# A change to a kernel

A Trainium2 kernel in raw Bass. Each change is traced through the code before it is run; then its result is given, and at the end why.

## The inputs

From the reference program:

~~~python
D_MODEL = 1024
BATCH = 1
SEQ = 256
DEPTH = 2
GRID_W = 64
CTX_LEN = 256
N_EVEN = (DEPTH + 1) // 2
N_ODD = DEPTH // 2
MIX_WIDTH = D_MODEL
DA_HEADS = 4
DA_DK = 64
DA_DV = 2 * DA_DK
MLA_HEADS = 4
MLA_NOPE = 128
MLA_ROPE = 64
MLA_V = 128
MLA_Q_LORA = 256
MLA_KV_LORA = 128
EV_IN = 3 * DA_HEADS * 2 * DA_DK + MLA_Q_LORA + MLA_KV_LORA + MLA_ROPE
NA_HEADS = 16
NA_DH = 64
NA_KH = 8
NA_KW = 16
D_FF = -(-8 * D_MODEL // (3 * 256)) * 256
ROPE_THETA = 10000.0
Q_BLOCK = 128
EPS = 1e-6
NEG_INF = -1e30
CHUNK = 64
PE_DIM = 256
M_HEADS = 4
M_DK = 256
M_DV = 256
M_QK = M_HEADS * M_DK
M_V = M_HEADS * M_DV
CONV_K = 4
R_HEADS = 4
R_DK = 256
R_DV = 512
R_QK = R_HEADS * R_DK
R_V = R_HEADS * R_DV
ROPE_BASE = 10000.0
D_FF_2 = 4 * D_MODEL
IN_SIZES = (M_QK, M_QK, M_V, M_V, M_HEADS, M_HEADS, R_QK, R_QK, R_V, R_V, D_MODEL, D_MODEL)
N_IN = M_QK * 2 + M_V * 2 + M_HEADS * 2 + R_QK * 2 + R_V * 2 + D_MODEL * 2
F_GATE_OFFSET = M_QK * 2 + M_V * 2 + M_HEADS
def setup_inputs(seed=0):
    out = dict(first_inputs(seed))
    for name, value in second_inputs(seed + 1).items():
        if name != "x":
            out[name + "_2"] = value
    return out
def setup_inputs(seed=0):
    import zlib
    import numpy as np
    out = dict(_drawn_inputs(seed))
    spreads = {}
    factors = {'da_q_g': 5.784,
     'da_k_g': 5.042,
     'da_lq1': 200.0,
     'da_lk1': 3.212,
     'da_lq2': 3.305,
     'mla_q_a_g': 8.0,
     'mla_kv_a_g': 5.48,
     'mla_q_g': 8.0,
     'mla_k_g': 8.0,
     'mla_kr_g': 8.0,
     'na_q_g': 8.0,
     'na_k_g': 8.0,
     'na_rpb': 5.832,
     'conv_b_2': 8.0,
     'm_norm_g_2': 3.234,
     'r_norm_g_2': 3.182,
     'b_ff2_2': 3.392,
     'norm3_g_2': 21.02,
     'b_ff1_2': 3.148}
    for name, (base, spread) in spreads.items():
        noise = np.random.default_rng([zlib.crc32(name.encode()), seed]).standard_normal(out[name].shape)
        drawn = base * np.exp(spread * noise) if base else spread * noise
        out[name] = __import__('jax').numpy.asarray(drawn.astype(out[name].dtype))
    for name, factor in factors.items():
        out[name] = (out[name] * factor).astype(out[name].dtype)
    return out
~~~

## The kernel

This version passes the check below. Parts that the changes do not touch are left out, as marked.

~~~python
from contextlib import ExitStack
import numpy as np
import concourse.bass as bass
from concourse import mybir
ALU = mybir.AluOpType
ACT = mybir.ActivationFunctionType
F32 = mybir.dt.float32
F32R = mybir.dt.float32r
AX_X = mybir.AxisListType.X
P = 128
D = 1024
KD = D // P
# ... lines 13 to 15 left out
DA_H, DA_DK, DA_DV = 4, 64, 128
ML_H, ML_NOPE, ML_ROPE, ML_V = 4, 128, 64, 128
ML_QL, ML_KVL = 256, 128
ML_QK = ML_NOPE + ML_ROPE
EV_IN = 3 * DA_H * 2 * DA_DK + ML_QL + ML_KVL + ML_ROPE
# ... lines 21 to 26 left out
R_H = 4
QK_SCALE = 1.0 / 16.0
NEG = -1e30
NC_ = 512
# ... lines 31 to 37 stand in the diff
REL_W = 2 * GRID_W - 1
COLS = [("cond", 2 * KD), ("mix_g", 2 * KD), ("ffn_g", 2 * KD), ("n1", 2 * KD), ("n2", 2 * KD), ("n3", 2 * KD),
# ... lines 40 to 46 stand in the diff
    for name, n in items:
        out[name] = (at, at + n)
        at += n
    return out, at
def tables():
    s, n = spans(TABS)
    t = np.zeros((P, n), np.float32)
# ... lines 54 to 59 stand in the diff
    ang = np.stack([(tok // GRID_W).astype(np.float32)[:, None] * inv,
                    (tok % GRID_W).astype(np.float32)[:, None] * inv], 1).astype(np.float32)
    by_tile = ang.reshape(TX, P, 2, half // 2).transpose(1, 0, 2, 3)
    put("cos", np.cos(by_tile))
    put("sin", np.sin(by_tile))
# ... lines 65 to 82 left out
        self.sem, self.name, self.plan, self.count = sem, name, plan, 0
    def now(self, *step, by=1):
        self.count += by
        self.plan[(self.name, step)] = self.count
        return self.sem, by
    def after(self, *step):
        return self.sem, self.plan.get((self.name, step), 1)
    def alias(self, *step):
        self.plan[(self.name, step)] = self.count
# ... lines 92 to 122 left out
def build_program(nc, plan, ins, out):
    x_d, ctx_d, chunks_d, cols_d, rows_d, tabs_d, modb_d, rel_d, brows_d, bgate_d, wgate_d, nrows_d, pT_d = ins
    ctx = ExitStack()
    with ctx:
        def sb(name, shape):
            return ctx.enter_context(nc.sbuf_tensor(name, shape, F32))
        def ev(name):
            return Event(ctx.enter_context(nc.semaphore(name)), name, plan)
# ... lines 131 to 150 left out
        X = place("X", 4 * D)[0][:, :].rearrange("p (t d) -> p t d", t=4)
# ... lines 152 to 154 left out
        SCR = place("SCR", 2048)[0]
        colt = place("colt", ncols)[0]
        rowt = place("rowt", nrows)[0]
        gt = rowt[0:4, 0:1280].rearrange("p (a t) -> p a t", a=5)
        tabt = place("tabt", ntabs)[0]
        wgate = place("wgate", 128)[0]
        wgh = place("wgate_hi", 128, F32R)[0]
        wgl = place("wgate_lo", 128, F32R)[0]
        pT = place("pT", 512)[0]
        bias_ = place("bias_ring", 2 * NC_)[0]
# ... lines 165 to 167 left out
        stat = place("stat", 216)[0]
        small = place("small", 64)[0]
# ... lines 170 to 173 left out
        ring = raw_[:, :].rearrange("p (s n) -> p s n", s=RING)
        w_hi = whi_[:, :].rearrange("p (s n) -> p s n", s=HI_RING)
        w_lo = wlo_[:, :].rearrange("p (s n) -> p s n", s=RING)
        PS = ctx.enter_context(nc.psum_tensor("PS", [P, 8, 512], F32))
        def col(name):
            return colt[:, cs[name][0]:cs[name][1]]
        def row(name):
            return rowt[:, rs[name][0]:rs[name][1]]
        def tab(name, parts=P):
            return tabt[0:parts, ts[name][0]:ts[name][1]]
        ident = tab("ident")
        def pair_of(t, n, k):
            return tuple(a[:, 0:k * n].rearrange("p (k t) -> p k t", k=k) for a in t)
        hT = {4: pair_of((xhi_, xlo_), 512, KD), 2: pair_of((xhi_, xlo_), 256, KD)}
# ... lines 188 to 190 left out
        z0 = big(0, 4 * EV_IN).rearrange("p (t c) -> p t c", t=4)
# ... lines 192 to 207 left out
        nk_ = big(2048, 4096).rearrange("p (t c) -> p t c", t=4)
        v["nv"] = big(6144, 4096).rearrange("p (t c) -> p t c", t=4)
        v["nqT"] = big(10240, 2048).rearrange("p (h t) -> p h t", h=8)
        v["nkT"] = free_a[:, :].rearrange("p (h t) -> p h t", h=8)
# ... lines 212 to 217 stand in the diff
        rg = big(0, 4096).rearrange("p (t c) -> p t c", t=2)
        conv_ins = [big(4096 + 1040 * i, 1036).rearrange("p (s t) -> p s t", s=4) for i in range(2)]
        rqkT = big(4096, 4096).rearrange("p (c t) -> p c t", c=16)
        rv = big(8192, 4096).rearrange("p (t c) -> p t c", t=2)
# ... lines 222 to 226 left out
        ymT = pair_of((bigr(4096, 2048), bigr(6144, 2048)), 256, 8)
        yrT = pair_of((bigr(0, 4096), bigr(8192, 4096)), 256, 16)
        merged = SCR[:, :].rearrange("p (t c) -> p t c", t=2)
        ffT = {l: pair_of((bigr(0, k * n), bigr(k * n, k * n)), n, k) for l, n, k in ((0, 512, 8), (1, 256, 22))}
# ... lines 231 to 236 stand in the diff
        bias_in = [ev(f"bias_in{i}") for i in range(2)]
        hi_ready, lo_ready = ev("hi_ready"), ev("lo_ready")
        shifted, pT_ready, wgate_ready = ev("shifted"), ev("pT_ready"), ev("wgate_ready")
        out_done = ev("out_done")
        vec_chain, act_chain = ev("vec_chain"), ev("act_chain")
        projected = ev("projected")
        stored = ev("stored")
        acted = ev("acted")
        turned = ev("turned")
        copied_v, copied_s = ev("copied_v"), ev("copied_s")
        x_ready, sums_ready, root_ready, normed = ev("x_ready"), ev("sums_ready"), ev("root_ready"), ev("normed")
        cond_ready, mod_rows, mod_turned = ev("cond_ready"), ev("mod_rows"), ev("mod_turned")
        mod_stored, mod_ready = ev("mod_stored"), ev("mod_ready")
        gate_diag, gates_bc = ev("gate_diag"), ev("gates_bc")
        lam_logit, lam_exp = ev("lam_logit"), ev("lam_exp")
        const_ready = ev("const_ready")
# ... lines 253 to 275 left out
                add(("mix", l), 8, tiles, parts(hT[4]), kind=("mod", 0))
# ... lines 277 to 303 left out
        def _(pe):
            reader = {}
            state = {"c": 0, "b": 0}
            split = []
            def claim(*banks):
                for b in banks:
                    if b in reader:
                        pe.wait_ge(*reader.pop(b))
            def take_raw(st, l):
                c = state["c"]
                state["c"] += 1
                plan.setdefault(("first chunk", st, l), c)
                pe.wait_ge(*w_in[c % RING].after(c))
                return c, ring[:, c % RING, :].rearrange("p (k n) -> p k n", k=KC)
            def take_chunk(st, l, k_tiles=KC):
# ... lines 319 to 328 stand in the diff
                mm.then_inc(*projected.now(st, l, j, g))
                plan[("last chunk", st, l, j)] = c
            def product(o, lhs, rhs, start, stop, group=False):
                more = dict(skip_group_check=True) if group else {}
                pe.matmul(o, lhs[0], rhs[0], start=start, stop=False, **more)
                pe.matmul(o, lhs[0], rhs[1], start=False, stop=False, **more)
# ... lines 335 to 341 stand in the diff
                        state["b"] += 1
                    for kg in range(-(-k_tiles // KC)):
                        if need and j == n0:
                            pe.wait_ge(*need(kg))
                        c, w = take_chunk(st, l)
                        for g in range(groups):
                            pair = (j * groups + g) % 2
                            if kg == 0:
                                claim(2 * pair, 2 * pair + 1)
                            for t in range(2):
                                for kt in range(KC * kg, min(KC * kg + KC, k_tiles)):
                                    mm = product(PS[:, 2 * pair + t, :], lhs(kt, 2 * g + t),
                                                 [a[:, kt - KC * kg, :] for a in w], kt == 0, kt == k_tiles - 1)
                            if kg == (k_tiles - 1) // KC:
                                ends(mm, c, st, l, j, g)
                                reader[2 * pair] = reader[2 * pair + 1] = freed.after(st, l, j, g)
# ... lines 358 to 363 stand in the diff
                        if need and j == n0:
                            pe.wait_ge(*need(kg))
                        c, w = take_chunk(st, l)
                        for g in range(groups):
                            pair = (j * groups + g) % 2
                            if kg == 0:
                                claim(2 * pair, 2 * pair + 1)
                            for s in range(4):
                                for kt in range(KC * kg, KC * kg + KC):
                                    mm = product(PS[:, 2 * pair + s // 2, (s % 2) * 256:(s % 2) * 256 + 256],
# ... lines 374 to 382 left out
            def turn(key, nb, tiles, src, width=P, ready=None):
                kind = copies[key][4]
                for b in range(nb):
                    claim(4 + b % 4)
                    for t in range(tiles):
                        if ready and b == 0:
                            pe.wait_ge(*ready(t))
                        mm = pe.transpose(PS[0:width, 4 + b % 4, t * P:(t + 1) * P], src(b, t), ident)
# ... lines 391 to 403 left out
            def norm(key, tiles):
                turn(key, KD, tiles, lambda b, t: xn[:, t, b * P:(b + 1) * P], ready=lambda t: normed.after(key, t))
                return copied(key)
            def attend(ph):
                us = units[ph]
                probT = probsT[ph].rearrange("p (b k) -> p b k", b=2)
                def scores(u):
# ... lines 411 to 414 left out
                    for i, mats in enumerate(d["scores"]):
                        for m, (a, b) in enumerate(mats):
                            mm = pe.matmul(PS[:, s + i, 0:d["nk"]], a, b, start=m == 0, stop=m == len(mats) - 1)
# ... lines 418 to 420 left out
                def turn_probs(u):
# ... lines 422 to 424 left out
                    for j in range(us[u]["nk"] // P):
                        keys = slice(j * P, (j + 1) * P)
                        if ph == "na":
                            mm = pe.matmul(PS[:, b, keys], probs[ph][:, slot, 0, keys], diag[:, u % 2, :],
                                           start=True, stop=True)
                        else:
                            prob = mix4[:, u % 2, :] if ph == "da" else probs[ph][:, slot, 0, :]
                            mm = pe.transpose(PS[:, b, keys], prob[:, keys], ident)
                    mm.then_inc(*probs_turned.now(ph, u))
                    reader[b] = probsT_ready.after(ph, u)
                def values(u):
# ... lines 436 to 440 left out
                    for j in range(n):
                        pT_, val = probT[:, u % 2, j * P:(j + 1) * P], d["value"][j]
                        lhs, rhs = (val, pT_) if ph == "na" else (pT_, val)
                        mm = pe.matmul(PS[:, b, 0:P], lhs, rhs, start=j == 0, stop=j == n - 1)
                    mm.then_inc(*attended.now(ph, u))
# ... lines 446 to 448 left out
                for u in range(len(us)):
                    if u + 2 < len(us):
                        scores(u + 2)
                    if u >= 1:
# ... lines 453 to 487 stand in the diff
                    pe.wait_ge(*gate_diag.after(l, n))
                    claim(b)
                    pe.matmul(PS[:, b, :], tab("ones"), G[:, n * 512:(n + 1) * 512],
                              start=True, stop=True).then_inc(*gates_bc.now(l, n))
                    reader[b] = acted.after("gates", l, n)
            def even_attention():
# ... lines 494 to 507 left out
                for st, first, k_tiles, width in (("uq", 0, 2, 384), ("ukv", 2, 1, 512)):
                    c, w = take_chunk(st, 0, 1)
                    for t in range(4):
                        pair = t % 2
                        claim(2 * pair, 2 * pair + 1)
                        for half in range(2):
                            for kt in range(k_tiles):
                                at = kt * 2 * width + half * width
                                mm = product(PS[:, 2 * pair + half, 0:width], tokens(cT)(first + kt, t),
# ... lines 517 to 529 left out
            def swiglu(l, tiles):
                g = tiles // 2
                need = norm(("ffn", l), tiles)
                n0 = 0
                for part, n in enumerate(FF_PARTS[l]):
                    project_feat("ffn_in", l, n, hT[tiles], g, n0=n0, need=need)
                    project_tok("ffn_out", l, 2, 2 * n, tokens(ffT[l]), g, n0=2 * part,
# ... lines 537 to 545 stand in the diff
            swiglu(0, 4)
            need = norm(("mix", 1), 4)
            project_tok("od_q", 1, 2, KD, tokens(hT[4]), 1, need=need)
            project_tok("od_kv", 1, 4, KD, tokens(hT[4]), 2)
# ... lines 550 to 558 left out
            def scores_pair(l, kind, h, qkT):
                b = 4 if kind == "m" else 4 + h % 2
                claim(b)
                for s in range(2):
                    cols = slice(0, 256) if s == 0 else slice(256, 384)
                    for j in range(2):
                        mm = pe.matmul(PS[:, b, cols], qkT[:, 8 + 2 * h + j, s * P:(s + 1) * P],
# ... lines 566 to 573 left out
            def values_pair(l, kind, h, val, dv):
# ... lines 575 to 577 left out
                for t in range(2):
                    blocks = [pb[:, 0:128]] if t == 0 else [pb[:, 128:256], pb[:, 256:384]]
                    for s, lhs in enumerate(blocks):
                        mm = pe.matmul(PS[:, 6 + t, 0:dv], lhs, val[:, s, h * dv:(h + 1) * dv],
# ... lines 582 to 588 left out
            for l in range(2):
# ... lines 590 to 637 left out
                for part in range(2):
                    project_feat("ff1", l, 4, hT[2], freed=ff_acted, n0=4 * part, need=need)
                    need = None
                    for nb in range(2):
# ... lines 642 to 644 left out
                        for kg in range(4):
# ... lines 646 to 650 left out
                            for t in range(2):
                                for kt in range(KC * kg, KC * kg + KC):
                                    mm = product(PS[:, 4 + 2 * nb + t, :], tokens(ff2T)(kt, t),
# ... lines 654 to 661 left out
                need = norm(("n3", l), 2)
# ... lines 663 to 665 left out
                for j in range(2):
                    claim(2 * j, 2 * j + 1)
                    for t in range(2):
                        for kt in range(2):
                            at = kt * 256 + t * P
                            mm = product(PS[:, 2 * j + t, :], [a[:, at:at + P] for a in pT2],
# ... lines 672 to 674 left out
                used(c)
            plan["split chunks"] = split
        @block.sync
        def _(sp):
            def first(st, l):
# ... lines 680 to 693 stand in the diff
                    sp.wait_ge(*projected.after("used", c - RING))
                if c == first("w_out", 1) + AHEAD:
                    for part in range(2):
                        if part == 0:
                            sp.wait_ge(*projected.after("od_kv", 1, 3, 1))
                        else:
                            sp.wait_ge(*turned.after("nak", 7))
                            sp.wait_ge(*copied_v.after("nak", 6))
                            sp.wait_ge(*copied_s.after("nak", 7))
                        heads = slice(part * 8, part * 8 + 8)
                        for t in range(TX):
                            for half in range(2):
                                row0 = NA_KH - 1 - (2 * t + half)
                                src = rel_d[:, heads, row0:row0 + NA_ROWS, :].rearrange("q h i c -> q h (i c)")
                                sp.dma_start(v["rel"][part][64 * half:64 * half + 64, t], src
                                             ).then_inc(*rel_in[part].now(by=16))
# ... lines 710 to 717 left out
                if ("bias", c - 2) in plan:
                    b = plan[("bias", c - 2)]
                    if b >= 2:
                        sp.wait_ge(*stored.after("bias", b - 2))
                    sp.dma_start(bias_ring[:, b % 2, :], brows_d[b:b + 1, :].partition_broadcast(P)
                                 ).then_inc(*bias_in[b % 2].now(b, by=16))
            sp.wait_ge(*x_ready.after("out"))
            sp.dma_start(out, xn[:, 0:2, :]).then_inc(*out_done.now(by=16))
            sp.wait_ge(out_done.sem, out_done.count)
        @block.gpsimd
        def _(pool):
            def diagonals(l):
                pool.wait_ge(*(mod_ready.after(0) if l == 0 else x_ready.after("ffn_out", 0)))
                for n, (kind, who, half) in enumerate(gate_list(l)):
                    k = kind * 8 + 4 * half
                    columns = modc[l][:, k:k + 4, who:who + 1].to_broadcast([P, 4, P])
# ... lines 734 to 763 stand in the diff
                    src = PS[0:width, 4 + b % 4, 0:tiles * P]
                    if kind == "plain":
                        if b % 2:
                            act.wait_ge(*turned.after(key, b))
                            act.activation(dst(b), src, ACT.Copy).then_inc(*copied_s.now(key, b))
                    elif kind == "parts":
                        act.wait_ge(*turned.after(key, b))
                        act.activation(dst(b)[0], src, ACT.Copy).then_inc(*copied_s.now(key, b))
                    elif kind[0] == "gain":
                        act.wait_ge(*turned.after(key, b))
                        act.activation(dst(b)[0], src, ACT.Copy, scale=gain_of(key, b)).then_inc(*copied_s.now(key, b))
                    else:
                        act.wait_ge(*shifted.after(key, b))
                        act.activation(dst(b)[0], SCR[:, 512 * (b % 4):512 * (b % 4) + tiles * P],
                                       ACT.Copy).then_inc(*copied_s.now(key, b))
            def norm(key, tiles, st=None, l=None, j0=0):
                for half in range(2):
                    if st:
                        split_for(st, l, j0 + half)
                    for t in range(tiles):
                        if st:
                            act.wait_ge(*x_ready.after(st, l, j0 + half, t // 2, t % 2))
                        cols = slice(512 * half, 512 * half + 512)
                        at = 12 * half + t
                        junk = xn[:, t, cols] if key == ("mix", 0) else SCR[:, 0:512]
                        link(act.activation(junk, X[:, t, cols], ACT.Square, accum_out=stat[:, at:at + 1]))
                        if half == 1:
                            link(act.activation(stat[:, 4 + t:5 + t], stat[:, 12 + t:13 + t], ACT.Sqrt,
                                                bias=stat[:, 16 + t:17 + t], scale=1.0 / D), root_ready, key, t)
                    if half == 0:
                        link(act.activation(stat[:, 16:16 + tiles], stat[:, 0:tiles], ACT.Identity, bias=eps,
                                            scale=1.0 / D))
                        act.activation(stat[:, 20:21], stat[:, 16:17], ACT.Sqrt)
                if key not in ("out", ("mix", 0)):
                    copy_turned(key)
# ... lines 799 to 802 left out
            def attend(ph):
# ... lines 804 to 815 left out
                def copy_probs(u):
                    act.wait_ge(*probs_turned.after(ph, u))
                    act.activation(probT[:, u % 2, 0:us[u]["nk"]], PS[:, attention_banks(ph, u)[1], 0:us[u]["nk"]],
                                   ACT.Copy).then_inc(*probsT_ready.now(ph, u))
# ... lines 820 to 825 left out
            def gates(l):
                for n in range(len(gate_list(l))):
                    act.wait_ge(*gates_bc.after(l, n))
                    act.activation(G[:, n * 512:(n + 1) * 512], PS[:, 5 + n % 3, :],
                                   ACT.Copy).then_inc(*acted.now("gates", l, n))
            def modulation(l, j0, n):
                for j in range(j0, j0 + n):
# ... lines 833 to 839 stand in the diff
                for j in range(11):
                    for g in range(tiles // 2):
                        pair = (j * (tiles // 2) + g) % 2
                        split_for("ffn_in", l, j)
                        act.wait_ge(*projected.after("ffn_in", l, j, g))
                        if j * (tiles // 2) + g >= 2:
                            jj, gg = divmod(j * (tiles // 2) + g - 2, tiles // 2)
                            act.wait_ge(*stored.after("hidden", l, jj, gg))
# ... lines 848 to 864 stand in the diff
            copy_turned("daq")
            copy_turned("dak")
            attend("da")
            root("cq", 4, 256)
# ... lines 869 to 875 left out
            modulation(1, 7, 2)
            root("mlak", 16, 128)
            modulation(1, 9, 1)
            copy_turned("qn")
# ... lines 880 to 886 stand in the diff
            swiglu(0, 4)
            norm(("mix", 1), 4, "ffn_out", 0, 4)
            split_for("od_q", 1, 1)
            root("naq", 32, 64)
            split_for("od_kv", 1, 1)
# ... lines 892 to 898 left out
            def in_place(st, l, n, buf, func, n0=0):
                for j in range(n0, n0 + n):
                    split_for(st, l, j)
                    act.wait_ge(*stored.after(st, l, j, 0))
# ... lines 903 to 988 left out
        def _(dve):
            def link(ins, e=vec_chain, *key):
                ins.then_inc(*e.now(*key))
                dve.wait_ge(e.sem, e.count)
            def copy_turned(key):
                nb, tiles, width, dst, kind = copies[key]
                def shift(b):
                    dve.wait_ge(*turned.after(key, b))
                    k, m = kind[1], modc[key[1]]
                    for i in range(tiles // 2):
                        at = 512 * (b % 4) + 256 * i
                        ins = dve.tensor_scalar(SCR[:, at:at + 256], PS[:, 4 + b % 4, 256 * i:256 * i + 256],
                                                m[:, (k + 1) * 8 + b, i:i + 1], m[:, k * 8 + b, i:i + 1],
                                                ALU.mult, ALU.add)
                    ins.then_inc(*shifted.now(key, b))
                for b in range(nb):
                    src = PS[0:width, 4 + b % 4, 0:tiles * P]
                    if kind == "plain":
                        if b % 2 == 0:
                            dve.wait_ge(*turned.after(key, b))
                            dve.tensor_copy(dst(b), src).then_inc(*copied_v.now(key, b))
                        continue
                    if kind[0] == "mod":
                        if b == 0:
                            shift(0)
                        if b + 1 < nb:
                            shift(b + 1)
                    dve.wait_ge(*copied_s.after(key, b))
                    hi, lo = dst(b)
                    if kind == "parts":
                        ins = dve.tensor_tensor(lo, src, hi.bitcast(F32), ALU.subtract)
                    elif kind[0] == "gain":
                        ins = dve.scalar_tensor_tensor(lo, src, gain_of(key, b), hi.bitcast(F32), ALU.mult, ALU.subtract)
                    else:
                        ins = dve.tensor_tensor(lo, SCR[:, 512 * (b % 4):512 * (b % 4) + tiles * P], hi.bitcast(F32),
                                                ALU.subtract)
                    ins.then_inc(*copied_v.now(key, b))
            def split(pair, src):
                link(dve.tensor_copy(pair[0], src))
                return dve.tensor_tensor(pair[1], src, pair[0].bitcast(F32), ALU.subtract)
            def norm(key, tiles):
                for t in range(tiles):
                    dve.wait_ge(*root_ready.after(key, t))
                    link(dve.reciprocal(stat[:, 8 + t:9 + t], stat[:, 4 + t:5 + t]))
                    dve.tensor_scalar(xn[:, t, :], X[:, t, :], stat[:, 8 + t:9 + t], None,
                                      ALU.mult).then_inc(*normed.now(key, t))
                if key not in ("out", ("mix", 0)):
                    copy_turned(key)
# ... lines 1037 to 1069 left out
            def attend(ph):
# ... lines 1071 to 1099 left out
                def outs(u):
                    d, b = us[u], attention_banks(ph, u)[2]
                    if ph == "na":
                        part, k, q = d["out"]
# ... lines 1104 to 1122 left out
            def modulation(l, part):
                if l == 0:
                    dve.wait_ge(*modb_in.after())
                j0 = sum(MOD_PARTS[l][:part])
                n = MOD_PARTS[l][part]
                dve.wait_ge(*mod_turned.after(l, j0 + n - 1))
                m = modc[l][:, 4 * j0:4 * (j0 + n), :]
# ... lines 1130 to 1138 stand in the diff
                         *((mod_ready, l) if kind == 4 else (vec_chain,)))
            def gated_add(st, l, j, g, pair, gate_of, xs):
                tmp = SCR[:, 1024:2048].rearrange("p (t n) -> p t n", t=2)
                dve.tensor_tensor(tmp[:, 0], PS[:, 2 * pair, :], gate_of[0], ALU.mult).then_inc(*vec_chain.now())
                dve.tensor_tensor(tmp[:, 1], PS[:, 2 * pair + 1, :], gate_of[1],
                                  ALU.mult).then_inc(*stored.now(st, l, j, g))
                dve.wait_ge(vec_chain.sem, vec_chain.count)
                dve.tensor_tensor(xs[:, 0], xs[:, 0], tmp[:, 0], ALU.add).then_inc(*x_ready.now(st, l, j, g, 0))
                dve.wait_ge(stored.sem, stored.count)
# ... lines 1148 to 1156 left out
            def store(st, l, n, groups, dst, n0=0):
                for j in range(n0, n0 + n):
                    for g in range(groups):
                        pair = (j * groups + g) % 2
                        o = dst(j, g)
                        dve.wait_ge(*projected.after(st, l, j, g))
                        dve.tensor_copy(o, pair_view(pair)[:, :, 0:o.shape[2]]).then_inc(*stored.now(st, l, j, g))
            def swiglu(l, tiles):
                g_n = tiles // 2
                norm(("ffn", l), tiles)
                n0 = 0
                for part, n in enumerate(FF_PARTS[l]):
                    for j in range(n0, n0 + n):
                        for g in range(g_n):
# ... lines 1171 to 1175 left out
                            split([a[:, k:k + 2, g * 256:(g + 1) * 256] for a in ffT[l]],
                                  s.rearrange("p (s t) -> p s t", s=2)).then_inc(*stored.now("hidden", l, j, g))
                    n0 += n
                    residual("ffn_out", l, 2, g_n, [gate(l, 5, g) for g in range(g_n)], 2 * part)
            def add_mask(part):
                dve.wait_ge(*rel_in[part].after())
# ... lines 1182 to 1203 stand in the diff
                rope(halves(qk[:, t]), t, squares)
            link(dve.memset(small[:, 16:17], 0.0), pre_turn, "da")
            modulation(1, 0)
            copy_turned("daq")
            copy_turned("dak")
# ... lines 1209 to 1239 left out
            link(dve.tensor_scalar(xn[:, :, 0:512], xn[:, :, 0:512], 1.0 - LAM_INIT, None, ALU.mult), y_ready, "ev", 0)
# ... lines 1241 to 1263 left out
            def biased(st, l, n, dst, n0=0, first_bank=0):
                for j in range(n0, n0 + n):
# ... lines 1266 to 1271 left out
                    ins = dve.tensor_tensor(dst(j), PS[:, bank:bank + 2, :], br, ALU.add)
                    ins.then_inc(*stored.now(st, l, j, 0))
                    stored.alias("bias", b)
            def layer_norms(l, key, h_buf, width, gain, gate_buf):
# ... lines 1276 to 1285 left out
                for t in range(2):
                    ins = dve.tensor_tensor(h_buf[t], h_buf[t], gain, ALU.mult)
                link(ins)
                dve.wait_ge(*tok_acted.after("mo" if key == "hm" else "rg", l, R_H * width // 512 - 1, 0))
                for t in range(2):
                    ins = dve.tensor_tensor(h_buf[t], h_buf[t], gate_buf[:, t, :], ALU.mult)
# ... lines 1292 to 1294 left out
            for l in range(2):
# ... lines 1296 to 1311 left out
                for j in range(4):
                    dve.wait_ge(*tap_ready.after(l, j))
                    for k in range(1, 4):
                        for s in range(4):
# ... lines 1316 to 1318 left out
                            ins = dve.scalar_tensor_tensor(o, conv_ins[j % 2][:, s, k:k + 256], wk, o, ALU.mult, ALU.add)
# ... lines 1320 to 1415 left out
                for j in range(2):
                    dve.wait_ge(*projected.after("w_out2", l, j, 0))
                    xs = X[:, 0:2, j * 512:(j + 1) * 512]
                    for t in range(2):
                        ins = dve.tensor_tensor(xs[:, t], xs[:, t], PS[:, 2 * j + t, :], ALU.add)
# ... lines 1421 to 1448 left out
def weight_chunks(w):
    k, n = w.shape
    kg, nb = -(-k // (KC * P)), -(-n // NC_)
    full = np.zeros((kg * KC * P, nb * NC_), w.dtype)
    full[:k, :n] = w
    return full.reshape(kg, KC, P, nb, NC_).transpose(3, 0, 2, 1, 4).reshape(nb * kg, P, CHUNK)
# ... lines 1455 to 1459 left out
def paired(w):
    g, u = w[:, :D_FF], w[:, D_FF:]
    return np.stack([g.reshape(-1, D_FF // 256, 256), u.reshape(-1, D_FF // 256, 256)], 2).reshape(w.shape)
def feature_cols(a):
    return a.reshape(-1, a.shape[-1] // P, P).transpose(2, 0, 1).reshape(P, -1)
# ... lines 1465 to 1473 stand in the diff
        chunks.append(weight_chunks(i["w_out"][l]))
        n0 = 0
        for n in FF_PARTS[l]:
            chunks += [weight_chunks(paired(i["ffn_w_in"][l])[:, 512 * n0:512 * (n0 + n)]),
                       weight_chunks(i["ffn_w_out"][l][256 * n0:256 * (n0 + n)])]
# ... lines 1479 to 1513 left out
def kernel(**inputs):
# ... lines 1515 to 1517 left out
    plan = {}
    for _ in range(2):
        nc = bacc.Bacc("TRN2", target_bir_lowering=False, num_devices=1, dynamic_dma_scratch_size=2048)
        ins = [nc.dram_tensor(n + "_in", a.shape, F32, kind="ExternalInput").ap() for n, a in zip(NAMES, arrays)]
# ... lines 1522 to 1525 left out
~~~

## The check

Each version is built for the chip and then run in the instruction-level simulator with its race detector on. The run must end, and the outputs must be finite and agree with the reference within bounds. A version can fail by a data race, a semaphore race, a deadlock, NaN or inf, wrong values, a read of memory that it has not written, or a refusal by the build. The simulator fills memory that was never written with NaN and refuses most reads of bytes that still belong to an earlier tile.

## Change 1, to the kernel above

~~~diff
--- before.py
+++ after.py
@@ -31,7 +31,9 @@
 KC = 4
 CHUNK = KC * NC_
 FF_PARTS = ((4, 4, 3), (11,))
-MOD_PARTS = ((12,), (3, 4, 3, 2))
+MOD_PARTS = ((4, 8), (3, 4, 3, 2))
+MOD_BANKS = 3
+EARLY_TABS = 130
 RING = 4
 HI_RING = 3
 AHEAD = HI_RING - 1
@@ -40,7 +42,7 @@
         ("b_mqk", 32), ("b_rqk", 32), ("conv_w", 128), ("conv_b", 32), ("b_ff1", 64)]
 ROWS = [("da_q_g", 64), ("da_k_g", 64), ("lq", 128), ("lk", 128), ("da_out_g", 128), ("mla_q_a_g", 256),
         ("mla_kv_a_g", 128), ("mla_q_g", 192), ("mla_k_g", 128), ("mla_kr_g", 64), ("na_q_g", 64), ("na_k_g", 64)]
-TABS = [("ident", 128), ("cos", 64), ("sin", 64), ("cosT", 256), ("sinT", 256), ("decay", 4 * 384), ("mask", 384),
+TABS = [("ident", 128), ("sel_c", 2), ("cos", 64), ("sin", 64), ("cosT", 256), ("sinT", 256), ("decay", 4 * 384), ("mask", 384),
         ("ones", 128), ("sel_h", 4 * 128), ("na_mask", GRID_W)]
 def spans(items):
     at, out = 0, {}
@@ -54,6 +56,7 @@
     def put(name, a):
         t[:a.shape[0], s[name][0]:s[name][1]] = a.reshape(a.shape[0], -1)
     put("ident", np.eye(P))
+    put("sel_c", np.arange(P)[:, None] % 32 == np.arange(2)[None, :])
     tok = np.arange(SEQ)
     half = DA_DK // 2
     inv = (np.float32(10000.0) ** (-np.arange(0, half, 2, dtype=np.float32) / np.float32(half))).astype(np.float32)
@@ -212,6 +215,7 @@
         v["rel"] = [free_b[:, :].rearrange("p (t h k) -> p t h k", t=2, h=NA_H // 2),
                     big(2048, 4096).rearrange("p (t h k) -> p t h k", t=2, h=NA_H // 2)]
         diag = bias_[:, 288:544].rearrange("p (b k) -> p b k", b=2)
+        cond = bias_[:, 544:800].rearrange("p (k c) -> p k c", c=32)
         yT_na = pair_of((xnr_[:, 0:2048], xnr_[:, 2048:4096]), 256, 8)
         units = attention_units(v)
         mqkT = big(0, 4096).rearrange("p (c t) -> p c t", c=16)
@@ -231,6 +235,7 @@
         ff2T = pair_of((bigr(0, 4096), bigr(4096, 4096)), 256, 16)
         pT2 = (bigr(0, 512), bigr(512, 512))
         cols_in = ev("cols_in")
+        ident_in = ev("ident_in")
         tab_in, x_in, rel_in, wgate_in = ev("tab_in"), ev("x_in"), [ev("rel_in0"), ev("rel_in1")], ev("wgate_in")
         modb_in, nrows_in, pT_in = ev("modb_in"), ev("nrows_in"), ev("pT_in")
         w_in = [ev(f"w_in{i}") for i in range(RING)]
@@ -319,10 +324,10 @@
                 c = state["c"]
                 state["c"] += 1
                 plan.setdefault(("first chunk", st, l), c)
+                hi_slot = len(split) % HI_RING
                 split.append(c)
                 pe.wait_ge(*lo_ready.after(c))
-                n = CHUNK // k_tiles
-                return c, tuple(a.rearrange("p (k n) -> p k n", k=k_tiles) for a in (w_hi[:, c % HI_RING, :], w_lo[:, c % RING, :]))
+                return c, tuple(a.rearrange("p (k n) -> p k n", k=k_tiles) for a in (w_hi[:, hi_slot, :], w_lo[:, c % RING, :]))
             def used(c):
                 projected.alias("used", c)
             def ends(mm, c, st, l, j, g=0):
@@ -335,7 +340,7 @@
                 return pe.matmul(o, lhs[1], rhs[0], start=False, stop=stop, **more)
             def tokens(pair):
                 return lambda kt, t: tuple(a[:, kt, t * P:(t + 1) * P] for a in pair)
-            def project_tok(st, l, n, k_tiles, lhs, groups=1, freed=stored, n0=0, biased=False, need=None):
+            def project_tok(st, l, n, k_tiles, lhs, groups=1, freed=stored, n0=0, biased=False, need=None, between=None):
                 for j in range(n0, n0 + n):
                     if biased:
                         plan[("bias", state["c"])] = state["b"]
@@ -358,6 +363,8 @@
                             elif g == groups - 1:
                                 mm.then_inc(*projected.now(("chunk", c)))
                         used(c)
+                        if between:
+                            between(2 * j + kg)
             def project_feat(st, l, n, rhs, groups=1, freed=stored, n0=0, need=None):
                 for j in range(n0, n0 + n):
                     for kg in range(2):
@@ -453,35 +460,37 @@
                         values(u - 1)
                     turn_probs(u)
                 values(len(us) - 1)
+            def mod_columns(l, j):
+                b = 5 + j % MOD_BANKS
+                claim(b)
+                for kg in range(2):
+                    c, w = take_raw("mod", l)
+                    for kt in range(4):
+                        mm = pe.matmul(PS[32 * kt:32 * kt + 32, b, :], cond[:, 4 * kg + kt, :], w[:, kt, :],
+                                       start=kg == 0, stop=kg == 1, skip_group_check=True)
+                    mm.then_inc(*projected.now("mod", l, j, kg))
+                    used(c)
+                reader[b] = mod_rows.after(l, j)
+            def mod_turn(l, j):
+                claim(4)
+                pe.wait_ge(*mod_rows.after(l, j))
+                for s in range(4):
+                    at = 8 * j + 2 * s
+                    mm = pe.matmul(PS[:, 4, at:at + 2], SCR[:, (j % 4) * 512 + s * P:(j % 4) * 512 + s * P + P],
+                                   tab("sel_c"), start=True, stop=True)
+                mm.then_inc(*mod_turned.now(l, j))
             def modulation(l, part):
-                if l == 0:
-                    pe.wait_ge(*cond_ready.after())
-                cond = small[:, 0:16].rearrange("p (k c) -> p k c", c=2)
-                def turn_rows(j):
-                    if (l, j) == (0, 0):
-                        pe.wait_ge(*tab_in.after())
-                    pe.wait_ge(*mod_rows.after(l, j))
-                    for s in range(4):
-                        at = 8 * j + 2 * s
-                        mm = pe.transpose(PS[:, 4, at:at + 2], SCR[0:2, (j % 4) * 512 + s * P:(j % 4) * 512 + s * P + P],
-                                          ident[0:2, 0:2])
-                    mm.then_inc(*mod_turned.now(l, j))
                 j0 = sum(MOD_PARTS[l][:part])
-                claim(4)
                 for j in range(j0, j0 + MOD_PARTS[l][part]):
-                    claim(j % 4)
-                    for kg in range(2):
-                        c, w = take_raw("mod", l)
-                        for kt in range(4):
-                            mm = pe.matmul(PS[0:2, j % 4, :], cond[:, 4 * kg + kt, :], w[:, kt, :],
-                                           start=kg == 0 and kt == 0, stop=kg == 1 and kt == 3)
-                        mm.then_inc(*projected.now("mod", l, j, kg))
-                        used(c)
-                    reader[j % 4] = mod_rows.after(l, j)
+                    mod_columns(l, j)
                     if j > j0:
-                        turn_rows(j - 1)
-                turn_rows(j)
+                        mod_turn(l, j - 1)
+                mod_turn(l, j)
                 reader[4] = mod_stored.after(l, part)
+            def mod_between(i):
+                if i:
+                    mod_turn(0, MOD_PARTS[0][0] + i - 1)
+                mod_columns(0, MOD_PARTS[0][0] + i)
             def gates(l):
                 for n in range(len(gate_list(l))):
                     b = 5 + n % 3
@@ -537,9 +546,14 @@
                                 need=lambda kg: stored.after("hidden", l, n0 + min(2 * kg + 2, n) - 1, g - 1))
                     n0 += n
                     need = None
+            pe.wait_ge(*cond_ready.after())
+            pe.wait_ge(*ident_in.after())
             modulation(0, 0)
             need = norm(("mix", 0), 4)
-            project_tok("ev_in", 0, 4, KD, tokens(hT[4]), 2, need=need)
+            project_tok("ev_in", 0, 4, KD, tokens(hT[4]), 2, need=need, between=mod_between)
+            mod_turn(0, 11)
+            reader[4] = mod_stored.after(0, 1)
+            pe.wait_ge(*tab_in.after())
             even_attention()
             turn("y0", KD, 4, lambda b, t: xn[:, t, b * P:(b + 1) * P], ready=lambda t: y_ready.after("ev", 0))
             project_tok("w_out", 0, 2, KD, tokens(hT[4]), 2, need=copied("y0"))
@@ -680,14 +694,15 @@
                 return plan.get(("first chunk", st, l), -9)
             sp.dma_start(colt[:, :], cols_d).then_inc(*cols_in.now(by=16))
             sp.dma_start(ring[:, 0, :], chunks_d[0]).then_inc(*w_in[0].now(0, by=16))
-            sp.dma_start(tabt[:, :], tabs_d).then_inc(*tab_in.now(by=16))
-            sp.dma_start(rowt[:, :], rows_d.partition_broadcast(P)).then_inc(*tab_in.now(by=16))
+            sp.dma_start(tabt[:, 0:EARLY_TABS], tabs_d[:, 0:EARLY_TABS]).then_inc(*ident_in.now(by=16))
             sp.dma_start(mod_bias, modb_d).then_inc(*modb_in.now(by=16))
-            n_bias = 0
             for c in range(1, n_chunks):
-                if c == 8:
+                if c == 2:
                     sp.dma_start(X[:, 0:2, :], x_d).then_inc(*x_in.now(by=16))
                     sp.dma_start(X[:, 2:4, :], ctx_d).then_inc(*x_in.now(by=16))
+                if c == 2 * MOD_PARTS[0][0] + 3:
+                    sp.dma_start(tabt[:, EARLY_TABS:], tabs_d[:, EARLY_TABS:]).then_inc(*tab_in.now(by=16))
+                    sp.dma_start(rowt[:, :], rows_d.partition_broadcast(P)).then_inc(*tab_in.now(by=16))
                     sp.dma_start(wgate[:, :], wgate_d).then_inc(*wgate_in.now(by=16))
                     sp.dma_start(bgate[:, :, :], bgate_d).then_inc(*wgate_in.now(by=16))
                 if c >= RING:
@@ -734,30 +749,37 @@
                     pool.tensor_tensor(G[:, n * 512:(n + 1) * 512].rearrange("p (k d) -> p k d", k=4),
                                        ident.unsqueeze(1).to_broadcast([P, 4, P]), columns,
                                        ALU.mult).then_inc(*gate_diag.now(l, n))
-            for c in plan["split chunks"]:
+            for i, c in enumerate(plan["split chunks"]):
                 if c == plan.get(("first chunk", "uq", 0)):
                     diagonals(0)
                 if c == plan.get(("first chunk", "w_out", 1)):
                     diagonals(1)
                 pool.wait_ge(*hi_ready.after(c))
-                pool.tensor_tensor(w_lo[:, c % RING, :], ring[:, c % RING, :], w_hi[:, c % HI_RING, :].bitcast(F32),
+                pool.tensor_tensor(w_lo[:, c % RING, :], ring[:, c % RING, :], w_hi[:, i % HI_RING, :].bitcast(F32),
                                    ALU.subtract).then_inc(*lo_ready.now(c))
         @block.scalar
         def _(act):
             def link(ins, e=act_chain, *key):
                 ins.then_inc(*e.now(*key))
                 act.wait_ge(e.sem, e.count)
-            chunks_left = list(plan["split chunks"])
-            def split_to(c):
-                while c is not None and chunks_left and chunks_left[0] <= c:
-                    n = chunks_left.pop(0)
+            chunks = plan["split chunks"]
+            place_of = {c: i for i, c in enumerate(chunks)}
+            state = {"split": 0}
+            def split_to(last):
+                while state["split"] < min(last + 1, len(chunks)):
+                    i = state["split"]
+                    n = chunks[i]
+                    state["split"] += 1
                     act.wait_ge(*w_in[n % RING].after(n))
-                    if n >= HI_RING:
-                        act.wait_ge(*projected.after("used", n - HI_RING))
-                    act.activation(w_hi[:, n % HI_RING, :], ring[:, n % RING, :], ACT.Copy).then_inc(*hi_ready.now(n))
+                    if i >= HI_RING:
+                        act.wait_ge(*projected.after("used", chunks[i - HI_RING]))
+                    act.activation(w_hi[:, i % HI_RING, :], ring[:, n % RING, :], ACT.Copy).then_inc(*hi_ready.now(n))
+            def split_up_to(c):
+                split_to(max(i for i, n in enumerate(chunks) if n <= c))
+            def split_before(st, l):
+                split_up_to(plan["first chunk", st, l] + AHEAD - 1)
             def split_for(st, l, j):
-                c = plan.get(("last chunk", st, l, j))
-                split_to(c if c is None else c + AHEAD)
+                split_up_to(plan["last chunk", st, l, j] + AHEAD)
             def copy_turned(key):
                 nb, tiles, width, dst, kind = copies[key]
                 for b in range(nb):
@@ -833,7 +855,7 @@
                     act.wait_ge(*projected.after("mod", l, j, 1))
                     if j >= 4:
                         act.wait_ge(*mod_turned.after(l, j - 4))
-                    act.activation(SCR[0:2, (j % 4) * 512:(j % 4) * 512 + 512], PS[0:2, j % 4, :],
+                    act.activation(SCR[:, (j % 4) * 512:(j % 4) * 512 + 512], PS[:, 5 + j % MOD_BANKS, :],
                                    ACT.Copy).then_inc(*mod_rows.now(l, j))
             def swiglu(l, tiles):
                 norm(("ffn", l), tiles, "w_out", l)
@@ -848,17 +870,21 @@
                         act.activation(SCR[:, pair * 512:pair * 512 + 512], PS[:, 2 * pair, :],
                                        ACT.Silu).then_inc(*unit_acted.now("ffn_in", l, j, g))
             act.wait_ge(*cols_in.after())
-            act.activation(small[:, 0:16], col("cond"), ACT.Silu).then_inc(*cond_ready.now())
+            act.wait_ge(*const_ready.after())
+            act.activation(cond[:, :, 0:2], col("cond").rearrange("p (k c) -> p k c", c=2),
+                           ACT.Silu).then_inc(*cond_ready.now())
+            act.wait_ge(*x_in.after())
+            norm(("mix", 0), 4)
+            modulation(0, 0, MOD_PARTS[0][0])
+            split_before("ev_in", 0)
+            copy_turned(("mix", 0))
+            act.wait_ge(*copied_v.after(("mix", 0), 7))
+            first_ev = place_of[plan["first chunk", "ev_in", 0]]
+            for i in range(MOD_PARTS[0][1]):
+                split_to(first_ev + min(i + AHEAD, 7))
+                modulation(0, MOD_PARTS[0][0] + i, 1)
             act.wait_ge(*lam_logit.after())
             act.activation(small[:, 20:22], small[:, 18:20], ACT.Exp).then_inc(*lam_exp.now())
-            modulation(0, 0, 9)
-            act.wait_ge(*const_ready.after())
-            act.wait_ge(*x_in.after())
-            norm(("mix", 0), 4)
-            modulation(0, 9, 3)
-            split_to(plan.get(("first chunk", "ev_in", 0), -AHEAD) + AHEAD - 1)
-            copy_turned(("mix", 0))
-            split_for("ev_in", 0, 3)
             gates(0)
             root("da", 64, 64)
             modulation(1, 0, 3)
@@ -880,7 +906,7 @@
             copy_turned("qr")
             copy_turned("kn")
             attend("mla")
-            split_to(plan.get(("first chunk", "w_out", 0), -AHEAD) + AHEAD - 1)
+            split_before("w_out", 0)
             root("dao", 16, 128)
             modulation(1, 10, 2)
             copy_turned("y0")
@@ -1130,9 +1156,9 @@
                 bias = mod_bias[:, l, 4 * j0:4 * (j0 + n)].unsqueeze(2).to_broadcast([P, 4 * n, 2])
                 link(dve.tensor_tensor(m, PS[:, 4, 8 * j0:8 * (j0 + n)].rearrange("p (k c) -> p k c", c=2), bias, ALU.add),
                      mod_stored, l, part)
-                if part + 1 < len(MOD_PARTS[l]):
-                    return
                 for kind, name in ((1, "mix_g"), (4, "ffn_g")):
+                    if not j0 <= 2 * kind + 1 < j0 + n:
+                        continue
                     m = modc[l][:, kind * 8:kind * 8 + 8, :]
                     g = col(name)[:, l * 8:l * 8 + 8].unsqueeze(2).to_broadcast([P, 8, 2])
                     link(dve.scalar_tensor_tensor(m, m, 1.0, g, ALU.add, ALU.mult),
@@ -1182,22 +1208,25 @@
                 rel = v["rel"][part].rearrange("p t h (i c) -> p (t h i) c", i=NA_ROWS)
                 link(dve.tensor_tensor(rel, rel, bc(tab("na_mask"), [P, rel.shape[1], GRID_W]), ALU.add))
             dve.memset(small[:, 60:61], 1.0)
+            dve.memset(cond, 0.0)
             link(dve.memset(eps, EPS), const_ready)
             dve.wait_ge(*cols_in.after())
+            norm(("mix", 0), 4)
+            modulation(0, 0)
+            copy_turned(("mix", 0))
             dve.wait_ge(*tab_in.after())
-            link(dve.tensor_tensor(SCR[:, 0:128], row("lq"), row("lk"), ALU.mult))
-            link(dve.tensor_reduce(small[:, 18:20], SCR[:, 0:128].rearrange("p (a d) -> p a d", a=2), AX_X, ALU.add),
+            dve.wait_ge(*wgate_in.after())
+            split((wgh[:, :], wgl[:, :]), wgate[:, :]).then_inc(*wgate_ready.now())
+            lam_product = stat[:, 0:128]
+            link(dve.tensor_tensor(lam_product, row("lq"), row("lk"), ALU.mult))
+            link(dve.tensor_reduce(small[:, 18:20], lam_product.rearrange("p (a d) -> p a d", a=2), AX_X, ALU.add),
                  lam_logit)
+            store("ev_in", 0, 4, 2, lambda j, g: z0[:, 2 * g:2 * g + 2, j * 512:min(j * 512 + 512, EV_IN)])
+            dve.wait_ge(stored.sem, stored.count)
             dve.wait_ge(*lam_exp.after())
             link(dve.tensor_tensor(small[:, 22:23], small[:, 21:22], small[:, 20:21], ALU.subtract))
             link(dve.tensor_scalar(neg_lam, small[:, 22:23], -LAM_INIT, None, ALU.add))
-            norm(("mix", 0), 4)
-            dve.wait_ge(*wgate_in.after())
-            split((wgh[:, :], wgl[:, :]), wgate[:, :]).then_inc(*wgate_ready.now())
-            modulation(0, 0)
-            copy_turned(("mix", 0))
-            store("ev_in", 0, 4, 2, lambda j, g: z0[:, 2 * g:2 * g + 2, j * 512:min(j * 512 + 512, EV_IN)])
-            dve.wait_ge(stored.sem, stored.count)
+            modulation(0, 1)
             qk = z0[:, :, 0:1024].rearrange("p t (g d) -> p t g d", d=64)
             group_rms("da", qk, squares, [(0, 8, row("da_q_g")), (8, 16, row("da_k_g"))])
             for t in range(TX):
@@ -1465,9 +1494,14 @@
 def lay_out(i):
     chunks = []
     mod = [weight_chunks(i["mod_w"][1])[2 * sum(MOD_PARTS[1][:n]):2 * sum(MOD_PARTS[1][:n + 1])] for n in range(4)]
+    mod_0, ev_in = weight_chunks(i["mod_w"][0]), weight_chunks(i["ev_w_in"][0])
     for l in range(2):
         if l == 0:
-            chunks += [weight_chunks(i["mod_w"][0]), weight_chunks(i["ev_w_in"][0]), mod[0], mod[1],
+            n0 = 2 * MOD_PARTS[0][0]
+            chunks.append(mod_0[:n0])
+            for n in range(MOD_PARTS[0][1]):
+                chunks += [ev_in[n:n + 1], mod_0[n0 + 2 * n:n0 + 2 * n + 2]]
+            chunks += [mod[0], mod[1],
                        flat_chunk(i["mla_w_uq"][0]), flat_chunk(i["mla_w_ukv"][0]), mod[2], mod[3]]
         else:
             chunks.append(weight_chunks(i["od_w_in"][0]))
~~~

### Trace

1. Hunks in order.
- Constants: `MOD_PARTS[0]` becomes (4, 8); `MOD_BANKS`, `EARLY_TABS` added.
- `TABS` gains `sel_c` (2 columns) after `ident`; `tables()` fills it.
- `cond` moves from `small[:, 0:16]` to `bias_[:, 544:800]`, viewed [P, 8, 32]. Event `ident_in` added.
- `w_hi` is indexed by split ordinal; `project_tok` gains `between`.
- PE modulation: four 32-partition matmuls per chunk into banks 5 to 7, then a `sel_c` matmul into bank 4.
- PE start: part 0 first, part 1 interleaved with `ev_in`.
- SP: tables in two DMAs, X at chunk 2, the rest at chunk 11.
- Pool and ACT follow the ordinal; ACT start reordered; `SCR` copies use 128 partitions.
- DVE: modulation finishes each scale when its part holds it; start reordered; `lam_product` in `stat[:, 0:128]`.
- `lay_out` interleaves chunks.

2. Chunk order. `lay_out` gives 8 chunks of `mod_0` (0 to 7), then eight times one `ev_in` chunk and two mod chunks. `EV_IN` is 1984, so four column blocks by two k groups are 8 chunks. Chunk 8+3i is `ev_in` i; 9+3i and 10+3i are mod column 4+i. PE calls `between(2 * j + kg)` after each `used(c)`, and `mod_columns(0, 4 + i)` takes two. i=0: 8, 9, 10; i=3: 17, 18, 19; i=7: 29, 30, 31. 8+16 is all 24 mod chunks. The orders agree.

3. Arithmetic of the new modulation. `PS[32 * kt:32 * kt + 32, b, :]` receives `cond[:, 4 * kg + kt, :]` (32 columns, two live) times `w[:, kt, :]`, started at kg=0 and stopped at kg=1. Partition 32kt+c then holds that kt's partial sum for condition c. Does a second `start` in the bank erase the first? The Trainium skill's PSUM page says the flag clears the bits over the bank only for the quadrants written, and each kt owns a quadrant. The output starts 0, 32, 64, 96 are the legal column tiles on the TensorE page. `sel_c` has a one where p % 32 == c, so `mod_turn` sums four partials and turns the row into [128, 2]. The result is the old one, reassociated.

4. Initialised bytes. The `sel_c` product reads all 128 partitions of `SCR`. ACT copies `PS[:, 5 + j % MOD_BANKS, :]`, all four quadrants written. The 30 dead columns of `cond` come from `dve.memset(cond, 0.0)`, ahead of the `eps` memset that raises `const_ready`; ACT waits that before writing columns 0:2, and PE waits `cond_ready`. VectorE is a strict FIFO, so the later increment covers the earlier memset. `ident` and `sel_c` are columns 0:130, exactly `EARLY_TABS`, and PE waits `ident_in`. No byte is unwritten.

5. `cond` placement. 544+256 = 800, inside 1024, and next to `diag` at 288:544. The bias ring rewrites these bytes; the printed bias DMAs belong to `biased` projections, whose DVE helper serves the later layer loop, and SP prefetches them only two chunks early. The last `cond` reads are the layer-1 mod chunks, before `w_out` of layer 0. Other tenants of `bias_` are in lines left out.

6. Deadlock at the start. ACT does `norm` before `modulation(0, 0, ...)`. X is requested at c=2, before any ring wait, and `norm` needs only X and `eps`. PE j=3 takes bank 5 and claims `mod_rows(0, 0)`; ACT reaches it after `norm`. DVE normalises first, then waits `mod_turned(0, 3)`, which PE issues before the turns. SP reaches c=11 after `used(6)`, within part 0, and there issues tables, rows and gates. This closes.

7. Deadlock in the interleave. ACT's trip i splits ordinal min(i+2, 7), chunk 14+3i, loaded after `used(10 + 3 * i)`, which is `mod_columns(0, 4 + i)`.
- i=0: chunks 11 and 14. `used(10)` needs ordinal 0, already split by `split_before` (8+1=9 holds only chunk 8), and bank 6 freed by the finished `mix` copy.
- i=1: chunk 17 needs `used(13)`; PE first passes `mod_turn(0, 4)`, fed by ACT's trip 0. Hi slot 0 needs `used(8)`.
- i=5: chunk 29 needs `used(25)` after `mod_turn(0, 8)`, fed by trip 4.
- i=6, 7: nothing new to split.
PE's banks 0 to 3 are freed by DVE's `store`, ahead of which stand only `tab_in`, `wgate_in` and the lambda product. `lam_exp` is waited after the store, and ACT reaches it after trip 7. No cycle.

8. `SCR` reuse. Does ACT overwrite shifted `mix` data? It waits `copied_v.after(("mix", 0), 7)`, after the last DVE read. Rows j and j-4 are ordered by `mod_turned(l, j - 4)`. Before DVE shifts into `SCR`, it waits `mod_turned(0, 3)`. Layer 1's first rows follow `gates(0)` on ACT, whose `gates_bc` comes after `mod_turn(0, 11)` on PE. Wider partitions meet no printed unordered reader.

9. `lam_product`. Its `stat[:, 0:128]` overlaps the norm statistics. DVE gets there after `copy_turned(("mix", 0))`, behind `copied_s` increments ACT issues after `norm`, including the dummy write of `stat[:, 20:21]`. Both lambda operations are linked. Rows have arrived by `tab_in`, whose final count is 32.

10. Bank 4 and scale finishing. Part 0 covers j 0 to 3, so kind 1 (2·1+1=3) finishes there, and `mix` needs only kinds 0 and 1. Kind 4 (9) is in 4..11 and raises `mod_ready(0)`. Layer 1: kind 1 in part 1, kind 4 (j 8, 9) in part 2 (7..9); `diagonals(1)` waits for a much later `x_ready`. `mod_turn` claims bank 4; `reader[4]` is set to `mod_stored` after each part, and DVE reads bank 4 only after the part's last turn.

11. Ordinal ring. PE uses `len(split)` before the append, Pool the `enumerate` index, ACT `i`: the same number. Reuse waits `used(chunks[i - 3])`, and PE's use follows `lo_ready`, so Pool's read is covered. `w_lo` keeps c % 4; `ring` reload already waits `used(c - RING)`.

12. Stricter lookups. `split_for` now indexes `plan["last chunk", ...]` without a default. PE's `ends` sets it for the printed projections. Some callers, including the ones splitting `uq` and `ukv`, are in lines left out; so is the PE order in which layer-1 modulation now claims banks 5 to 7. Nothing printed breaks there: gates and turns register readers and ACT's printed order (gates, modulation, copies) matches.

13. The `tabt` table itself grows by 8 bytes per partition from `sel_c`; the total cannot be formed.

14. No fault follows from the printed lines. The riskiest new access is ACT's full-width write of `SCR` for mod column 4 over the shifted `mix` data; `act.wait_ge(*copied_v.after(("mix", 0), 7))` closes it. The remaining doubt is in step 12. The forecast is a pass.

Verdict before the run: it passes the check (chance of passing: 77 in 100).

### Result

The version passed the check. It also gave the right result on a Trainium2 chip.

## Why change 1 passed

A near version deadlocked:

~~~text
DeadlockException: Deadlock detected!
simulate(): machine quiescent with 35 timeline(s) still parked — deadlock:
  core 0 I-14821: parked on SemWait { wait: SyncWait { sync_type: semaphore, id: 124, ant_name: Some("projected"), wait_mode: sem_ge_imm, wait_value: Some(35), wait_reg: None }, receive_overhead_ns: 0 }
  core 0 I-15558: parked on SemWait { wait: SyncWait { sync_type: semaphore, id: 138, ant_name: Some("mod_ready"), wait_mode: sem_ge_imm, wait_value: Some(1), wait_reg: None }, receive_overhead_ns: 35 }
[cut]
~~~

From that version to this one:

~~~diff
--- before.py
+++ after.py
@@ -775,8 +775,10 @@
                         act.wait_ge(*projected.after("used", chunks[i - HI_RING]))
                     act.activation(w_hi[:, i % HI_RING, :], ring[:, n % RING, :], ACT.Copy).then_inc(*hi_ready.now(n))
+            def split_up_to(c):
+                split_to(max(i for i, n in enumerate(chunks) if n <= c))
             def split_before(st, l):
-                split_to(place_of[plan["first chunk", st, l]] + AHEAD - 1)
+                split_up_to(plan["first chunk", st, l] + AHEAD - 1)
             def split_for(st, l, j):
-                split_to(place_of[plan["last chunk", st, l, j]] + AHEAD)
+                split_up_to(plan["last chunk", st, l, j] + AHEAD)
             def copy_turned(key):
                 nb, tiles, width, dst, kind = copies[key]
@@ -880,9 +882,8 @@
             first_ev = place_of[plan["first chunk", "ev_in", 0]]
             for i in range(MOD_PARTS[0][1]):
-                split_to(first_ev + i + AHEAD)
+                split_to(first_ev + min(i + AHEAD, 7))
                 modulation(0, MOD_PARTS[0][0] + i, 1)
             act.wait_ge(*lam_logit.after())
             act.activation(small[:, 20:22], small[:, 18:20], ACT.Exp).then_inc(*lam_exp.now())
-            split_for("ev_in", 0, 3)
             gates(0)
             root("da", 64, 64)
~~~

The easiest place to break was ACT's interleaved loop: how far it splits ahead before it copies the next modulation row.

The line that holds is `split_to(first_ev + min(i + AHEAD, 7))`. By `lay_out`, `ev_in` is ordinals 0 to 7, up to chunk 29. Ordinal 8 is `uq`, chunk 46, behind 14 layer-1 mod chunks (32 to 45).

The near version had `split_to(first_ev + i + AHEAD)`. In trip i=6 that reaches ordinal 8 before `modulation(0, 10, 1)`. Chunk 46 needs `used(42)`, a layer-1 mod chunk, while PE likely stands in `mod_turn(0, 10)` waiting for the row ACT has not copied: a cycle.

The count fits the message. `projected` stands at 8 after part 0, and at 34 after chunk 29; 35 is the first half of column 11, chunk 30. The parked wait for 35 is therefore likely SP's `used` wait before loading chunk 34. The wait on `mod_ready` 1 is likely Pool's `diagonals(0)`, since DVE's second part cannot finish.

`split_up_to` limits the look-ahead of `split_before` and `split_for` by counting it in raw chunks; its separate effect was not run. The near version's `split_for("ev_in", 0, 3)`, which is removed, asked for ordinal 7+2 = 9 ahead of `gates(0)`. The deciding rule comes from the code: in-order queues, a ring of 4, and semaphore waits. The simulator passed it, and a separate chip run was right.

The trace in hindsight. The forecast was right. Step 7 decided it: chunk 14+3i needs `used(10 + 3 * i)`, and "i=6, 7: nothing new to split" is the bound the near version lacked.

One claim is false in step 7: "ahead of which stand only `tab_in`, `wgate_in` and the lambda product". The first norm, `modulation(0, 0)`, `copy_turned(("mix", 0))` and the gate-weight `split` also precede `store`; step 6 covers the modulation wait, so the conclusion stands.

Step 12 rested on left-out callers of `split_for` and the layer-1 PE order; step 5 left other tenants of `bias_` open. The pass settles these for the simulator, and the chip result was also right. Step 13 formed no total; the build accepted it.

To carry over. When raw chunks are interleaved among split chunks in one load ring, check that an engine's look-ahead, counted in split ordinals, never reaches a chunk whose load depends on work that engine issues later.
